# A change to a kernel

A Trainium2 kernel in Tile for eight cores. Each change is traced through the code before it is run; then its result is given, and at the end why.

## The reference

~~~python
import jax, jax.numpy as jnp
from jax import lax
import numpy as np
D_MODEL = 1024
BATCH = 1
SEQ = 2048
DEPTH = 1
GLA_HEADS = 4
GLA_WIDTH = 512
GLA_DV = GLA_WIDTH // GLA_HEADS
GLA_DK = GLA_DV // 2
GLA_KEY = GLA_HEADS * GLA_DK
GATE_RANK = 16
GATE_NORMALIZER = 16.0
GLA_CHUNK = 64
SG_GROUPS = 4
SG_WIDTH = 512
SG_CH = SG_WIDTH // SG_GROUPS
SG_CHUNK = 128
MIX_WIDTH = GLA_WIDTH + SG_WIDTH
D_FF = -(-8 * D_MODEL // (3 * 256)) * 256
NORM_EPS = 1e-5
W_Q = GLA_KEY
W_K = GLA_KEY
W_V = GLA_WIDTH
W_GLR = GATE_RANK
W_GOUT = GLA_WIDTH
W_SU = SG_WIDTH
W_SV = SG_WIDTH
IN_COLS = W_Q + W_K + W_V + W_GLR + W_GOUT + W_SU + W_SV
SPLITS = (W_Q,
          W_Q + W_K,
          W_Q + W_K + W_V,
          W_Q + W_K + W_V + W_GLR,
          W_Q + W_K + W_V + W_GLR + W_GOUT,
          W_Q + W_K + W_V + W_GLR + W_GOUT + W_SU)
kernel_name = "gla_sgu_parallel_hybrid_block"
def rms_norm(x, w):
    xf = x.astype(jnp.float32)
    y = xf * lax.rsqrt(jnp.mean(xf * xf, axis=-1, keepdims=True) + NORM_EPS)
    return (y * w.astype(jnp.float32)).astype(x.dtype)
def layer_norm(x, w, b):
    xf = x.astype(jnp.float32)
    mu = jnp.mean(xf, axis=-1, keepdims=True)
    var = jnp.mean(jnp.square(xf - mu), axis=-1, keepdims=True)
    y = (xf - mu) * lax.rsqrt(var + NORM_EPS)
    return (y * w.astype(jnp.float32) + b.astype(jnp.float32)).astype(x.dtype)
def gla_chunked(q, k, v, log_a):
    B, T, H, DK = q.shape
    DV = v.shape[-1]
    C = GLA_CHUNK
    N = T // C
    def blk(t):
        return t.reshape(B, N, C, H, t.shape[-1])
    q, k, v, log_a = blk(q), blk(k), blk(v), blk(log_a)
    b = jnp.cumsum(log_a, axis=2)
    b_last = b[:, :, -1:]
    q_dec = q * jnp.exp(b)
    k_inv = k * jnp.exp(-b)
    k_end = k * jnp.exp(b_last - b)
    scores = jnp.einsum('bnihd,bnjhd->bnhij', q_dec, k_inv)
    causal = jnp.tril(jnp.ones((C, C), dtype=bool))
    scores = jnp.where(causal, scores, jnp.zeros((), scores.dtype))
    o_intra = jnp.einsum('bnhij,bnjhe->bnihe', scores, v)
    u = jnp.einsum('bnjhd,bnjhe->nbhde', k_end, v)
    decay = jnp.moveaxis(jnp.exp(b_last[:, :, 0]), 1, 0)
    def step(state, inp):
        d, un = inp
        return d[..., None] * state + un, state
    s0 = jnp.zeros((B, H, DK, DV), q.dtype)
    _, s_prev = lax.scan(step, s0, (decay, u))
    o_inter = jnp.einsum('bnihd,nbhde->bnihe', q_dec, s_prev)
    return (o_intra + o_inter).reshape(B, T, H, DV)
def spatial_gate(u, v, ln_w, ln_b, w_s, b_s):
    B, T, G, Cc = v.shape
    N = T // SG_CHUNK
    v = layer_norm(v, ln_w, ln_b).reshape(B, N, SG_CHUNK, G, Cc)
    causal = jnp.tril(jnp.ones((SG_CHUNK, SG_CHUNK), dtype=bool))
    w = jnp.where(causal, w_s, jnp.zeros((), w_s.dtype))
    mixed = jnp.einsum('gts,bnsgc->bntgc', w, v) + jnp.transpose(b_s)[None, None, :, :, None]
    return u * mixed.reshape(B, T, G, Cc)
def setup_float32(seed: int = 0) -> dict:
    key = jax.random.key(0)
    ks = jax.random.split(key, 20)
    f32 = jnp.float32
    def nrm(k, shape, scale):
        return jax.random.normal(k, shape, f32) * scale
    return {
        "x": jax.random.normal(ks[0], (BATCH, SEQ, D_MODEL), f32),
        "norm1_w": 1.0 + nrm(ks[1], (DEPTH, D_MODEL), 0.02),
        "w_in": nrm(ks[2], (DEPTH, D_MODEL, IN_COLS), D_MODEL ** -0.5),
        "w_gate_up": nrm(ks[3], (DEPTH, GATE_RANK, GLA_KEY), GATE_RANK ** -0.5),
        "b_gate_up": nrm(ks[4], (DEPTH, GLA_KEY), 0.1),
        "gla_norm_w": 1.0 + nrm(ks[5], (DEPTH, GLA_DV), 0.02),
        "sg_ln_w": 1.0 + nrm(ks[6], (DEPTH, SG_GROUPS, SG_CH), 0.02),
        "sg_ln_b": nrm(ks[7], (DEPTH, SG_GROUPS, SG_CH), 0.02),
        "sg_w_s": nrm(ks[8], (DEPTH, SG_GROUPS, SG_CHUNK, SG_CHUNK), SG_CHUNK ** -0.5),
        "sg_b_s": 1.0 + nrm(ks[9], (DEPTH, SG_GROUPS, SG_CHUNK), 0.02),
        "w_out": nrm(ks[10], (DEPTH, MIX_WIDTH, D_MODEL), MIX_WIDTH ** -0.5),
        "norm2_w": 1.0 + nrm(ks[11], (DEPTH, D_MODEL), 0.02),
        "w_ffn_gate": nrm(ks[12], (DEPTH, D_MODEL, D_FF), D_MODEL ** -0.5),
        "w_ffn_up": nrm(ks[13], (DEPTH, D_MODEL, D_FF), D_MODEL ** -0.5),
        "w_ffn_down": nrm(ks[14], (DEPTH, D_FF, D_MODEL), D_FF ** -0.5),
        "final_norm_w": 1.0 + nrm(ks[15], (D_MODEL,), 0.02),
    }
def reference_float32(x, norm1_w, w_in, w_gate_up, b_gate_up, gla_norm_w, sg_ln_w, sg_ln_b,
              sg_w_s, sg_b_s, w_out, norm2_w, w_ffn_gate, w_ffn_up, w_ffn_down,
              final_norm_w):
    B, T, _ = x.shape
    f32 = jnp.float32
    h = x
    for l in range(DEPTH):
        n = rms_norm(h, norm1_w[l])
        z = jnp.einsum('btd,dc->btc', n, w_in[l])
        q, k, v, g_lr, g_out, su, sv = jnp.split(z, SPLITS, axis=-1)
        qh = q.reshape(B, T, GLA_HEADS, GLA_DK).astype(f32) * (GLA_DK ** -0.5)
        kh = k.reshape(B, T, GLA_HEADS, GLA_DK).astype(f32)
        vh = v.reshape(B, T, GLA_HEADS, GLA_DV).astype(f32)
        gk = jnp.einsum('btr,rk->btk', g_lr, w_gate_up[l]) + b_gate_up[l]
        log_a = (jax.nn.log_sigmoid(gk.astype(f32)) / GATE_NORMALIZER).reshape(B, T, GLA_HEADS, GLA_DK)
        o = gla_chunked(qh, kh, vh, log_a)
        o = rms_norm(o, gla_norm_w[l]) * jax.nn.silu(g_out.reshape(B, T, GLA_HEADS, GLA_DV).astype(f32))
        o_gla = o.reshape(B, T, GLA_WIDTH).astype(x.dtype)
        su = jax.nn.gelu(su, approximate=False).reshape(B, T, SG_GROUPS, SG_CH)
        sv = jax.nn.gelu(sv, approximate=False).reshape(B, T, SG_GROUPS, SG_CH)
        o_sg = spatial_gate(su, sv, sg_ln_w[l], sg_ln_b[l], sg_w_s[l], sg_b_s[l]).reshape(B, T, SG_WIDTH)
        mix = jnp.concatenate([o_gla, o_sg], axis=-1)
        h = h + jnp.einsum('btc,cd->btd', mix, w_out[l])
        n2 = rms_norm(h, norm2_w[l])
        a = jnp.einsum('btd,df->btf', n2, w_ffn_gate[l])
        bu = jnp.einsum('btd,df->btf', n2, w_ffn_up[l])
        h = h + jnp.einsum('btf,fd->btd', jax.nn.silu(a) * bu, w_ffn_down[l])
    return rms_norm(h, final_norm_w)
_first_inputs = setup_float32
def setup_float32(seed=0):
    import zlib
    import numpy as np
    out = dict(_first_inputs(seed))
    spreads = {}
    factors = {'b_gate_up': 3.391,
     'gla_norm_w': 6.367,
     'sg_ln_w': 8.0,
     'sg_ln_b': 8.0,
     'sg_b_s': 7.039,
     'norm2_w': 4.461,
     'final_norm_w': 2.863}
    for name, (base, spread) in spreads.items():
        noise = np.random.default_rng([zlib.crc32(name.encode()), seed]).standard_normal(out[name].shape)
        drawn = base * np.exp(spread * noise) if base else spread * noise
        out[name] = __import__('jax').numpy.asarray(drawn.astype(out[name].dtype))
    for name, factor in factors.items():
        out[name] = (out[name] * factor).astype(out[name].dtype)
    return out
_narrow_inputs = setup_float32
def setup_float32(seed=0):
    out = dict(_narrow_inputs(seed))
    wider = {'gla_norm_w': 3.64, 'sg_ln_w': 4.49, 'sg_ln_b': 4.52, 'sg_b_s': 3.78, 'final_norm_w': 3.22}
    for name, times in wider.items():
        mean = out[name].mean()
        out[name] = (mean + times * (out[name] - mean)).astype(out[name].dtype)
    return out
_drawn_inputs = setup_float32
def setup_float32(seed=0):
    import zlib
    import numpy as np
    out = dict(_drawn_inputs(seed))
    spreads = {}
    factors = {}
    for name, (base, spread) in spreads.items():
        noise = np.random.default_rng([zlib.crc32(name.encode()), seed]).standard_normal(out[name].shape)
        drawn = base * np.exp(spread * noise) if base else spread * noise
        out[name] = __import__('jax').numpy.asarray(drawn.astype(out[name].dtype))
    for name, factor in factors.items():
        out[name] = (out[name] * factor).astype(out[name].dtype)
    return out
def setup_inputs():
    return {k: jnp.asarray(v).astype(jnp.bfloat16) for k, v in setup_float32(0).items()}
def reference(**inputs):
    out = reference_float32(**{k: v.astype(jnp.float32) for k, v in inputs.items()})
    return jax.tree.map(lambda v: v.astype(jnp.bfloat16), out)
~~~

## The kernel

This version passes the check below. Parts that the changes do not touch are left out, as marked.

~~~python
import numpy as np
import ml_dtypes
import concourse.bass as bass
import concourse.tile as tile
from concourse import libnrt, mybir
BF = mybir.dt.bfloat16
F32 = mybir.dt.float32
ACT = mybir.ActivationFunctionType
ALU = mybir.AluOpType
ENG = mybir.EngineType
GROUPS = [list(range(8))]
P = 128
KD = 8
T = 256
NT = 2
FF = 2816
NF = FF // P
EPS = 1e-5
def input_shard_spec():
    return {"x": (None, ("core_a", "core_b", "hbm"), None)}
def _bf(a):
    return np.ascontiguousarray(a.astype(ml_dtypes.bfloat16))
def kernel(tc, ins, outs):
# ... lines 24 to 31 left out
    V, S, G, PE = nc.vector, nc.scalar, nc.gpsimd, nc.tensor
# ... lines 33 to 37 left out
    with ExitStack() as es:
# ... lines 39 to 45 left out
        def psum(name, tag="mm", bufs=4, dtype=F32, cols=512):
            return ps.tile([P, cols], dtype, name=name, tag=tag, bufs=bufs)
        def route(arm):
            r = arm.logical % 8
            dst = libnrt.logical_to_physical_core_id(arm.logical - r, arm.node_id_4)
            pa = libnrt.PhysicalAddress.from_phys(dst)
            return r, pa, libnrt.get_dma_mask_from_physical(arm.pa.phys, dst)
        def arrivals(arm):
            base = arm.logical - arm.logical % 8
            dst = arm.pa.phys
            return sum(
                bin(libnrt.get_dma_mask_from_physical(libnrt.logical_to_physical_core_id(base + r, arm.node_id_4), dst)).count("1")
                for r in range(1, 8))
        es.enter_context(tc.manual_schedule(engines={ENG.PE, ENG.SP, ENG.DVE, ENG.Activation, ENG.Pool}))
        warm = cp.tile([P, 512], BF, name="warm")
        V.memset(warm[:], 0.0)
        S.preload_act_table_set("natural_log_exp_and_others")
        ident = cp.tile([P, P], BF, name="ident")
        G.memset(ident[:], 0.0)
        G.affine_select(out=ident[:], in_=ident[:], compare_op=ALU.not_equal, fill=1.0, base=0, pattern=[[-1, P]], channel_multiplier=1)
        urecv = gl.tile([P, 8, 256], BF, name="urecv")
        drecv = gl.tile([P, 8, 2], F32, name="drecv")
        xch_cm = tc.collective(replica_groups=GROUPS, shared_outs=[urecv[:], drecv[:]], sems=2)
        xch = xch_cm.__enter__()
        def small(eng, dst, src):
            eng.dma_start(out=dst, in_=src)
        x_sb = gl.tile([P, NT, 1024], BF, name="x_sb")
        vecw = cp.tile([P, 16], BF, name="vecw")
        wf4 = cp.tile([P, 256], BF, name="wf4")
        vecg = cp.tile([P, P], BF, name="vecg")
        wgu = cp.tile([P, 256], BF, name="wgu")
        glt = gl.tile([P, NT, P], BF, name="glt")
        for z in (wgu, vecg, glt):
            V.memset(z[:], 0.0)
        nc.sync.dma_start(out=x_sb[:, 0, :], in_=x[0, 0:P, :])
        nc.sync.dma_start(out=x_sb[:, 1, :], in_=x[0, P:2 * P, :])
        small(nc.scalar, vecw[:, 0:8], ins["norm1_w"][0, :].rearrange("(p k) -> p k", k=KD))
        wqk = wp.tile([P, KD, 512], BF, name="wqk", tag="wA", bufs=5)
# ... lines 84 to 86 left out
        small(nc.gpsimd, vecg[2:3, :], ins["gla_norm_w"][:, :])
        def win_load(t_, lo, n):
            return nc.sync.dma_start(out=t_, in_=w_in[0, :, lo:lo + n].rearrange("(p k) c -> p k c", k=KD))
        def win_half(t_, lo, n, hf):
            return nc.sync.dma_start(out=t_, in_=w_in[0, :, lo:lo + n].rearrange("(p k) c -> p k c", k=KD)[:, hf * 4:hf * 4 + 4, :])
        def wtile(name, n, tag, bufs):
            return wp.tile([P, KD, n], BF, name=name, tag=tag, bufs=bufs)
# ... lines 94 to 103 left out
        smask = cp.tile([P, P], BF, name="smask")
        ws = cp.tile([P, 4, P], BF, name="ws")
        bs_bc = cp.tile([P, 512], BF, name="bs_bc")
        lnb_bc = cp.tile([P, 512], BF, name="lnb_bc")
        lnw_bc = cp.tile([P, 512], BF, name="lnw_bc")
        rmask = cp.tile([P, 8], F32, name="rmask")
        pid = nc.sync.partition_id()
        small(nc.sync, smask[:], smask_d[:, :])
        small(nc.sync, rmask[:], rank_d[bass.ds(pid, 1), :].broadcast_to([P, 8]))
        epsc = cp.tile([P, 1], F32, name="epsc")
        V.memset(epsc[:], EPS)
        win_load(wsu[:, :, 0:256], 1552, 256)
        small(nc.sync, lnw_bc[:], ins["sg_ln_w"][:, :, :].rearrange("o g c -> o (g c)").broadcast_to([P, 512]))
        small(nc.sync, lnb_bc[:], ins["sg_ln_b"][:, :, :].rearrange("o g c -> o (g c)").broadcast_to([P, 512]))
        small(nc.sync, vecw[:, 8:16], ins["norm2_w"][0, :].rearrange("(p k) -> p k", k=KD))
        for a in range(4):
            small(nc.sync, wf4[a * 32:(a + 1) * 32, :], ins["final_norm_w"][a * 256:(a + 1) * 256].rearrange("(o c) -> o c", o=1).broadcast_to([32, 256]))
        small(nc.sync, ws[:], ins["sg_w_s"][0, :, :, :].rearrange("g t s -> t g s"))
        small(nc.sync, bs_bc[:], ins["sg_b_s"][:, :, :].rearrange("o g t -> o (g t)").broadcast_to([P, 512]))
        mhalf = cp.tile([P, 8], F32, name="mhalf")
        V.memset(mhalf[:], -0.5)
        ones_b = cp.tile([P, P], BF, name="ones_b")
        V.memset(ones_b[:], 1.0)
        ones_c = ones_b[:, 0:1]
        qz = gl.tile([P, 2, 2, T], BF, name="qz")
        V.memset(qz[:], 0.0)
        qgz = gl.tile([P, 2, 2, T], BF, name="qgz")
        V.memset(qgz[:], 0.0)
        def mean_eps(tmp, ss, n, scale):
            V.tensor_scalar(tmp[0:ss.shape[0], 0:n], ss, scale, EPS, ALU.mult, ALU.add)
        def rsq(dst, tmp, n):
            G.tensor_tensor(dst, tmp[0:dst.shape[0], 0:n], mhalf[0:dst.shape[0], 0:n], ALU.pow)
        def rstd_of(dst, ss, n, scale):
            tmp = sp.tile([P, 8], F32, name="ms", tag="ms")
            mean_eps(tmp, ss, n, scale)
            rsq(dst, tmp, n)
        def diag(col):
            hi = sp.tile([P, P], BF, name="dgh", tag="dgh")
            lo = sp.tile([P, P], BF, name="dgl", tag="dgl")
            V.tensor_scalar(hi[:], ident[:], col, None, ALU.mult)
            V.scalar_tensor_tensor(lo[:], ident[:], col, hi[:], ALU.mult, ALU.subtract)
            return hi, lo
        def row_mm(r_ps, t, dg):
            for i, part in enumerate(dg):
                PE.matmul(r_ps[:, t * P:(t + 1) * P], ones_b[:], part[:], start=(i == 0 and t == 0), stop=(i == 1), skip_group_check=True)
        def feat(dst_ps, w, src, c0, j):
            for k in range(KD):
                PE.matmul(dst_ps[:, j * T:(j + 1) * T], w[:, k, c0:c0 + P], src[:, k, :], start=(k == 0), stop=(k == KD - 1))
        def tok(dst_ps, w, src, t):
            for k in range(KD):
                PE.matmul(dst_ps[:], src[:, k, t * P:(t + 1) * P], w[:, k, :], start=(k == 0), stop=(k == KD - 1))
        wm_ps = psum("wm_ps")
        for i in range(5):
            PE.matmul(wm_ps[:], warm[:, 0:P], warm[:], start=True, stop=True)
        vT = cp.tile([P, 32], F32, name="vT")
        V.tensor_copy(vT[:, 0:8], vecw[:, 0:8])
        nT = ap.tile([P, KD, T], BF, name="nT", tag="nT", bufs=1)
        xT = gl.tile([P, KD, T], BF, name="xT")
        ss1 = cp.tile([P, NT], F32, name="ss1")
        rs1 = cp.tile([P, NT], F32, name="rs1")
        pts = []
        for t in range(NT):
            if t == 0:
                pt = [ps.tile([P, 4, P], BF, name="xT_ps", tag="tr", bufs=2) for _ in range(2)]
                where = [(k // 4, k % 4) for k in range(KD)]
            else:
                pt = [ps.tile([P, 4, P], BF, name="xT_ps", tag="o", bufs=2) for _ in range(2)]
                pt.append(ps.tile([P, 4, P], BF, name="xT_ps", tag="mm", bufs=4))
                where = [(0, 0), (0, 1), (0, 2), (0, 3), (1, 0), (1, 1), (2, 0), (2, 1)]
            if t == 1:
                PE.matmul(wm_ps[:], warm[:, 0:P], warm[:], start=True, stop=True)
            for k in range(KD):
                PE.transpose(pt[where[k][0]][:, where[k][1], :], x_sb[:, t, k:1024:KD], ident[:])
            pts.append(pt)
            junk = sp.tile([P, 1024], BF, name="junk", tag="junk", bufs=1)
            S.activation(junk[:], x_sb[:, t, :], ACT.Square, accum_out=ss1[:, t:t + 1])
            if t == 1:
                ms1 = sp.tile([P, 8], F32, name="ms", tag="ms")
            for hf in range(2):
                ksl = slice(hf * 4, hf * 4 + 4)
                if t == 1 and hf == 1:
                    for k in range(4, 6):
# ... lines 186 to 191 left out
                V.tensor_tensor(nT[:, ksl, t * P:(t + 1) * P], pt[hf][:],
                                vT[:, hf * 4:hf * 4 + 4].unsqueeze(2).broadcast_to([P, 4, P]), ALU.mult)
        for hf in range(2):
            S.copy(xT[:, hf * 4:hf * 4 + 4, 0:P], pts[0][hf][:])
# ... lines 196 to 199 left out
        rmb = cp.tile([P, 8], F32, name="rmb")
        zero8 = cp.tile([P, 8], F32, name="zero8")
        V.memset(zero8[:], 0.0)
        glr_ps = psum("glr_ps")
        def k_mm(m, ks, c0, n):
            for k in ks:
                PE.matmul(k_ps[:, m * T + c0:m * T + c0 + n], wqk[:, k, 256 + m * P:256 + (m + 1) * P], nT[:, k, c0:c0 + n],
                          start=(m == 0 and k == 0 and c0 == 0), stop=(k == KD - 1), skip_group_check=True)
        for t in range(NT):
            for m in range(2):
                k_mm(m, range(4), t * P, P)
            for k in range(KD):
                PE.matmul(glr_ps[:, t * 16:(t + 1) * 16], nT[:, k, t * P:(t + 1) * P], wglr[:, k, :], start=(k == 0), stop=(k == KD - 1), skip_group_check=True)
        V.tensor_tensor(glt[:, :, 0:16], glr_ps[:, 0:32].rearrange("p (t c) -> p t c", t=NT), rs1[:].unsqueeze(2).broadcast_to([P, NT, 16]), ALU.mult)
        k_mm(0, range(4, KD), 0, T)
        vg_ps = ps.tile([P, 1024], BF, name="vg_ps", tag="tr", bufs=2)
# ... lines 216 to 218 left out
        glr = gl.tile([P, T], BF, name="glr")
# ... lines 220 to 229 left out
        R1 = gl.tile([P, T], F32, name="R1")
        nTs = gl.tile([P, KD, T], BF, name="nTs")
        R1b = R1[:].unsqueeze(1).broadcast_to([P, 2, T])
        za = gl.tile([P, 2, T], F32, name="za")
        zm = gl.tile([P, 2, T], F32, name="zm", tag="zm", bufs=1)
        B = gl.tile([P, 2, T], F32, name="B")
        bt = gl.tile([P, 3, 2], F32, name="bt")
        DD = gl.tile([P, 3, 2], F32, name="DD")
        ekt = gl.tile([P, 2, T], BF, name="ekt")
        ktot = gl.tile([P, 2, T], BF, name="ktot")
        k_sb = gl.tile([P, 2, T], BF, name="k_sb")
        v_sb = gl.tile([P, NT, 512], BF, name="v_sb")
        for m in range(2):
            S.activation(za[:, m, :], gk[m][:, 0:T], ACT.Abs, bias=vT[:, 8 + m:9 + m])
            V.tensor_scalar(zm[:, m, :], gk[m][:, 0:T], vT[:, 8 + m:9 + m], 0.0, ALU.add, ALU.min)
        for m in range(2):
            S.activation(za[:, m, :], za[:, m, :], ACT.Exp, scale=-1.0)
# ... lines 247 to 251 left out
        V.tensor_copy(R1[:], r1_ps[:, 0:T])
        G.tensor_tensor(nTs[:], nT[:], R1[:].unsqueeze(1).broadcast_to([P, KD, T]), ALU.mult)
        for m in range(2):
            V.tensor_tensor_scan(B[:, m, :], zm[:, m, :], za[:, m, :], 0.0, ALU.add, ALU.subtract)
# ... lines 256 to 258 left out
        dsend = gl.tile([P, 2], F32, name="dsend")
        V.tensor_copy(dsend[:], bt[:, 2, :])
        inc2 = xch.remote_dma_broadcast_einops(drecv[:], dsend[:], remote_sem=xch.sems[0], repeat="R p f -> S p R f")
        V.tensor_tensor(bt[:, 1, :], bt[:, 2, :], bt[:, 0, :], ALU.subtract)
        S.activation(DD[:], bt[:], ACT.Exp)
# ... lines 264 to 268 left out
        for k in range(KD):
            if k == 4:
                kT = gl.tile([P, NT, 256], BF, name="kT")
                kt_ps = ps.tile([P, NT, 256], BF, name="kt_ps", tag="tr", bufs=2)
# ... lines 273 to 277 left out
        Bl = gl.tile([P, 2, 4, 64], F32, name="Bl", tag="zm", bufs=1)
        B4 = B[:].rearrange("p m (c j) -> p m c j", j=64)
        V.tensor_copy(Bl[:, :, 0, :], B4[:, :, 0, :])
        for m in range(2):
            V.tensor_tensor(Bl[:, m, 1:4, :], B4[:, m, 1:4, :], B4[:, m, 0:3, 63:64].broadcast_to([P, 3, 64]), ALU.subtract)
        Bl2 = Bl[:].rearrange("p m c j -> p m (c j)")
        en = gl.tile([P, 2, T], BF, name="en")
        S.activation(en[:], Bl2, ACT.Exp, scale=-1.0 / 16)
        V.tensor_copy(kT[:], kt_ps[:])
        q_sb = gl.tile([P, 2, T], BF, name="q_sb")
# ... lines 288 to 291 left out
        def sv_mm(t, ks):
            for k in ks:
                PE.matmul(sv_pss[t][:], nTs[:, k, t * P:(t + 1) * P], wsv[:, k, :], start=(k == 0), stop=(k == KD - 1))
# ... lines 295 to 302 left out
        u0 = gl.tile([P, 256], F32, name="u0")
        S.copy(u0[:], ut[0][:, 0:256])
        ep = gl.tile([P, 2, T], BF, name="ep")
        S.activation(ep[:], Bl2, ACT.Exp, scale=1.0 / 16)
        V.tensor_scalar(rmb[:], rmask[:], 1e4, -1e4, ALU.mult, ALU.add)
        kinv = gl.tile([P, 2, T], BF, name="kinv")
        V.tensor_tensor(kinv[:], k_sb[:], en[:], ALU.mult)
        usend = gl.tile([P, 256], BF, name="usend")
        for m in range(2):
            ucopy = V.scalar_tensor_tensor(usend[:, m * P:(m + 1) * P], u0[:, m * P:(m + 1) * P], DD[:, 1, m:m + 1], ut[1][:, m * P:(m + 1) * P], ALU.mult, ALU.add)
        kend = gl.tile([P, 4, P], BF, name="kend")
        kv4 = kinv[:].rearrange("p m (t c j) -> p (m t) c j", c=2, j=64)
        ep4 = ep[:].rearrange("p m (t c j) -> p (m t) c j", c=2, j=64)
        G.tensor_copy(kend[:, :, 64:P], kv4[:, :, 1, :])
        inc = xch.remote_dma_broadcast_einops(urecv[:], usend[:], remote_sem=xch.sems[1], repeat="R p f -> S p R f")
        xch.wait_inc(xch.sems[0], inc2, acquire=[drecv[:]])
        Lm = gl.tile([P, 2, 8], F32, name="Lm")
        Lc = gl.tile([P, 2, 8], F32, name="Lc")
        W = gl.tile([P, 2, 8], F32, name="W")
        V.tensor_tensor(Lm[:], drecv[:].rearrange("p r m -> p m r"), rmask[:].unsqueeze(1).broadcast_to([P, 2, 8]), ALU.mult)
        V.tensor_tensor(qz[0:64, 0, :, :], q_sb[0:64, :, :], ep[0:64, :, :], ALU.mult)
        for m in range(2):
            V.tensor_tensor_scan(Lc[:, m, :], Lm[:, m, :], zero8[:], 0.0, ALU.add, ALU.subtract)
        V.tensor_tensor(qz[64:128, 1, :, :], q_sb[64:128, :, :], ep[64:128, :, :], ALU.mult)
        V.scalar_tensor_tensor(Lm[:], Lc[:], -1.0, rmb[:].unsqueeze(1).broadcast_to([P, 2, 8]), ALU.mult, ALU.add)
        for m in range(2):
            S.activation(W[:, m, :], Lm[:, m, :], ACT.Exp, bias=Lc[:, m, 7:8])
        V.tensor_tensor(kend[:, :, 0:64], kv4[:, :, 0, :], ep4[:, :, 0, 63:64].broadcast_to([P, 4, 64]), ALU.mult)
        def decayed_q(h):
            hs = slice(h * 64, h * 64 + 64)
            src = qz[hs, h, :, :].rearrange("p m (t c j) -> p (m t) c j", c=2, j=64)
            dst = qgz[hs, h, :, :].rearrange("p m (t c j) -> p (m t) c j", c=2, j=64)
            G.tensor_copy(dst[:, :, 0, :], src[:, :, 0, :])
            G.tensor_tensor(dst[:, :, 1, :], src[:, :, 1, :], ep4[hs, :, 0, 63:64].broadcast_to([64, 4, 64]), ALU.mult)
        for h in range(2):
            decayed_q(h)
        xch.wait_inc(xch.sems[1], inc, acquire=[urecv[:]])
        xch_cm.__exit__(None, None, None)
        held = win_load(wsu[:, :, 256:512], 1808, 256)
        tc.add_manual_dep(held.ins, ucopy.ins.name, mybir.DependencyInfo(mybir.DependencyClass.Sync, mybir.DependencyReason.DATA))
        wgo = wtile("wgo", 512, "wA", 5)
        win_load(wgo[:], 1040, 512)
        wo = wp.tile([P, KD, 1024], BF, name="wo", tag="wo", bufs=1)
        for hf in (1, 0):
            nc.sync.dma_start(out=wo[:, hf * 4:hf * 4 + 4, :], in_=w_out[0, hf * 512:(hf + 1) * 512, :].rearrange("(k p) c -> p k c", p=P))
        fgroups = [(i * 512, 512) for i in range(5)] + [(2560, 256)]
        wgt, wut = [], []
        for gi, (lo, n) in enumerate(fgroups):
            for w, lst, nm in ((w_g, wgt, "wg"), (w_u, wut, "wu")):
                a = wtile(f"{nm}{gi}", 512, "wB", 6)[:, :, 0:n]
                nc.sync.dma_start(out=a, in_=w[0, :, lo:lo + n].rearrange("(p k) c -> p k c", k=KD))
                lst.append(a)
        wdt = []
        for gi, (lo, n) in enumerate(fgroups):
            d = wp.tile([P, 4, 1024], BF, name=f"wd{gi}", tag="wA", bufs=5) if gi < 5 else wp.tile([P, KD, 1024], BF, name="wd5", tag="wo", bufs=1)
            nc.sync.dma_start(out=d[:, 0:n // P, :], in_=w_d[0, lo:lo + n, :].rearrange("(k p) c -> p k c", p=P))
            wdt.append(d)
        uw = gl.tile([P, 7, 256], BF, name="uw")
        sinb = gl.tile([P, NT, 256], BF, name="sinb")
        for m, E in ((1, G), (0, V)):
            E.tensor_tensor(uw[:, :, m * P:(m + 1) * P], urecv[:, 0:7, m * P:(m + 1) * P], W[:, m, 0:7].unsqueeze(2).broadcast_to([P, 7, P]), ALU.mult)
            msl = slice(m * P, (m + 1) * P)
            E.tensor_tensor(uw[:, 0:3, m * P:(m + 1) * P], uw[:, 0:3, m * P:(m + 1) * P], uw[:, 3:6, m * P:(m + 1) * P], ALU.add)
            E.tensor_tensor(uw[:, 0:2, msl], uw[:, 0:2, msl], uw[:, 2:7:4, msl], ALU.add)
            E.tensor_tensor(sinb[:, 0, msl], uw[:, 0, msl], uw[:, 1, msl], ALU.add)
        vh = gl.tile([P, NT, 512], BF, name="vh")
        vn = gl.tile([P, NT, 512], BF, name="vn")
        sT = gl.tile([P, NT, 4, P], BF, name="sT")
        svs = []
        for t in range(NT):
            sv_mm(t, range(2, KD) if t == 0 else range(KD))
            sv = sp.tile([P, 512], BF, name="sv", tag="sv")
            S.activation(sv[:], sv_pss[t][:], ACT.Gelu)
# ... lines 376 to 387 left out
        for t in range(NT):
            st6 = sp.tile([P, 4, 6], F32, name="st6", tag="st6")
            mv = sp.tile([P, 4, 2], F32, name="mv", tag="mv")
# ... lines 391 to 394 left out
            rs = sp.tile([P, 4], F32, name="rs_ln", tag="rs_ln")
# ... lines 396 to 398 left out
        for t in range(NT):
            V.tensor_tensor(sT[:, t, :, :], s_pss[t][:].rearrange("p (h i) -> p h i", h=4),
                            smask[:].unsqueeze(1).broadcast_to([P, 4, P]), ALU.mult)
        su = gl.tile([P, 4, T], BF, name="su")
        su_pss = [psum("su_ps")]
        for i in range(2):
            feat(su_pss[0], wsu, nTs, i * P, i)
        wt_ps = ps.tile([P, 4, P], BF, name="wt_ps", tag="tr", bufs=2)
        for g in range(4):
            PE.transpose(wt_ps[:, g, :], ws[:, g, :], ident[:])
        wsT = cp.tile([P, 4, P], BF, name="wsT")
# ... lines 410 to 413 left out
        for t in range(NT):
            nb = sp.tile([P, 4], F32, name="nb", tag="nb")
            V.scalar_tensor_tensor(nb[:], mvs[t][:, :, 0], -1.0, rss[t][:], ALU.mult, ALU.mult)
            nbs.append(nb)
        for g in range(4):
            V.tensor_scalar(vn[:, 0, g * P:(g + 1) * P], svs[0][:, g * P:(g + 1) * P], rss[0][:, g:g + 1], nbs[0][:, g:g + 1], ALU.mult, ALU.add)
        G.tensor_tensor(za[:, 0, :].rearrange("p (m c) -> p m c", m=2), sinb[:, 0, :].rearrange("p (m c) -> p m c", m=2),
                        DD[:, 0, :].unsqueeze(2).broadcast_to([P, 2, P]), ALU.mult)
        G.tensor_tensor(sinb[:, 1, :], za[:, 0, :], u0[:], ALU.add)
        for j in range(2):
# ... lines 424 to 427 left out
        V.tensor_copy(vT[:, 11:19], vecw[:, 8:16])
        V.tensor_tensor(wsT[:], wt_ps[:], smask[:].unsqueeze(1).broadcast_to([P, 4, P]), ALU.mult)
        for t in range(NT):
            V.tensor_tensor(vn[:, t, :], vn[:, t, :], lnw_bc[:], ALU.mult)
            V.tensor_tensor(vh[:, t, :], vn[:, t, :], lnb_bc[:], ALU.add)
        sgo = gl.tile([P, NT, 512], BF, name="sgo")
        mixT = gl.tile([P, KD, T], BF, name="mixT")
        ops_ = [psum("o_ps", tag="o", bufs=2) for t in range(NT)]
        def o_mm(t):
            o_ps = ops_[t]
            for hd in range(4):
                m, h = hd // 2, hd % 2
                osl = o_ps[:, hd * P:(hd + 1) * P]
                PE.matmul(osl, sT[:, t, hd, :], v_sb[:, t, hd * P:(hd + 1) * P], start=(hd == 0), stop=False, skip_group_check=True)
                PE.matmul(osl, qgz[:, h, m, t * P:(t + 1) * P], sinb[:, t, m * P:(m + 1) * P], start=False, stop=(hd == 3), skip_group_check=True)
        def mix_mm(t):
            mx_ps = psum("mx_ps")
            for g in range(4):
                gsl = slice(g * P, (g + 1) * P)
                PE.matmul(mx_ps[:, gsl], vh[:, t, gsl], wsT[:, g, :], start=True, stop=True, skip_group_check=True)
            mb = sp.tile([P, 512], BF, name="mb", tag="og")
            V.tensor_tensor(mb[:], mx_ps[:], bs_bc[:], ALU.add)
            V.tensor_tensor(mixT[:, 4:8, t * P:(t + 1) * P], mb[:].rearrange("p (g t) -> p g t", g=4), su[:, :, t * P:(t + 1) * P], ALU.mult)
        ogs, dos, sos = [], [], []
        go_ps = [None, None]
        for t in range(NT):
# ... lines 454 to 456 left out
            if t == 0:
                o_mm(0)
                o_mm(1)
                for u in range(NT):
                    so = sp.tile([P, 4], F32, name="so", tag="so")
                    jk = sp.tile([P, P], BF, name="jk", tag="jk")
# ... lines 463 to 468 left out
        for t in range(NT):
            ro = sp.tile([P, 4], F32, name="ro", tag="ro")
            rstd_of(ro[:], sos[t][:], 4, 1.0 / P)
            ros.append(ro)
            if t == 0:
                og = sp.tile([P, 512], BF, name="og", tag="og")
                V.tensor_tensor(og[:], ops_[0][:], sgo[:, 0, :], ALU.mult)
                ogs.append(og)
        for t in range(NT):
            do = sp.tile([P, 4, P], BF, name="do", tag="do")
            V.tensor_tensor(do[:], ident[:].unsqueeze(1).broadcast_to([P, 4, P]), ros[t][:].unsqueeze(2).broadcast_to([P, 4, P]), ALU.mult)
            dos.append(do)
            if t == 0:
                og = sp.tile([P, 512], BF, name="og", tag="og")
                V.tensor_tensor(og[:], ops_[1][:], sgo[:, 1, :], ALU.mult)
                ogs.append(og)
        def normed_o(t):
            ot_ps = ps.tile([P, 4, P], F32, name="ot_ps", tag="tr", bufs=2)
            for hd in range(4):
                PE.matmul(ot_ps[:, hd, :], ogs[t][:, hd * P:(hd + 1) * P], dos[t][:, hd, :], start=True, stop=True, skip_group_check=True)
            V.tensor_scalar(mixT[:, 0:4, t * P:(t + 1) * P], ot_ps[:], vT[:, 10:11], None, ALU.mult)
        hps = []
        for ks in (range(4, 8), range(4)):
            for j in range(4):
                if ks[0] == 4:
                    hps.append(psum("h_ps"))
                    if j >= 2:
                        normed_o(j - 2)
                for i in range(2):
                    d0 = j * 2 + i
                    for k in ks:
                        PE.matmul(hps[j][:, i * T:(i + 1) * T], wo[:, k, d0:1024:KD], mixT[:, k, :], start=(k == 4 and i == 0), stop=(k == 3), skip_group_check=True)
        hT = ap.tile([P, KD, T], F32, name="hT")
        n2T = ap.tile([P, KD, T], BF, name="n2T", tag="nT", bufs=1)
        sq2 = gl.tile([P, KD, T], BF, name="sq2")
        for j in range(4):
            jsl = slice(j * 2, j * 2 + 2)
            V.tensor_tensor(hT[:, jsl, :], hps[j][:].rearrange("p (i t) -> p i t", i=2), xT[:, jsl, :], ALU.add)
            k = j * 2
            V.tensor_scalar(n2T[:, k, :], hT[:, k, :], vT[:, 11 + k:12 + k], None, ALU.mult)
            S.activation(n2T[:, k + 1, :], hT[:, k + 1, :], ACT.Copy, scale=vT[:, 12 + k:13 + k])
            S.activation(sq2[:, jsl, :], hT[:, jsl, :], ACT.Square)
        S.preload_act_table_set("sqrt_and_others")
        acc2 = cp.tile([P, T], BF, name="acc2")
        V.tensor_tensor(sq2[:, 0:2, :], sq2[:, 0:2, :], sq2[:, 2:4, :], ALU.add)
        V.tensor_tensor(sq2[:, 4:6, :], sq2[:, 4:6, :], sq2[:, 6:8, :], ALU.add)
        V.tensor_tensor(sq2[:, 0:2, :], sq2[:, 0:2, :], sq2[:, 4:6, :], ALU.add)
        V.tensor_tensor(acc2[:], sq2[:, 0, :], sq2[:, 1, :], ALU.add)
        def gate_up(dst, w, fp, ks):
            for i in range(2):
                f = fp * 2 + i
                for k in ks:
                    PE.matmul(dst[:, i * T:(i + 1) * T], w[f // 4][:, k, (f % 4) * P:(f % 4) * P + P], n2T[:, k, :],
                              start=(k == 0 and i == 0), stop=(k == KD - 1), skip_group_check=True)
        ab = [(psum("a_ps"), psum("b_ps"))]
        for ks in (range(6), range(6, 8)):
            gate_up(ab[0][0], wgt, 0, ks)
            gate_up(ab[0][1], wut, 0, ks)
        gl_cm.__exit__(None, None, None)
        fp_ = es.enter_context(tc.sbuf_pool(name="ffn", bufs=1, reuse_waits="tile"))
        gT = fp_.tile([P, NF, T], BF, name="gT")
        R2 = fp_.tile([P, T], F32, name="R2")
        R2b = R2[:].unsqueeze(1).broadcast_to([P, 2, T])
        pieces = [(0, 128), (128, 80), (208, 48)]
        ev = [fp_.tile([P, 8, (n + 31) // 32, 256], BF, name=f"every{i}") for i, (_, n) in enumerate(pieces)]
        for e in ev:
            G.memset(e[:], 0.0)
        yhs = [fp_.tile([P, KD, P], BF, name=f"yh{i}") for i in range(2)]
        for i in range(2):
            G.memset(yhs[i][:], 0.0)
        sqa = fp_.tile([P, P], F32, name="sqa")
        wdp = [None] * 6
        def regroup(E, f):
            g, i = f // 4, f % 4
            if wdp[g] is None:
                wdp[g] = wtile(f"wdp{g}", 512, "wB", 6)[:].rearrange("p k c -> p (k c)").rearrange("p (f c) -> p f c", f=4)
            o = wdp[g][:, i, :].rearrange("p (d c) -> p d c", d=KD)
            src = wdt[g][:, i, :].rearrange("p (c d) -> p d c", d=KD)
            if E is S:
                S.copy(o, src)
            else:
                E.tensor_copy(o, src)
        moves = {8: [(G, 0), (S, 1), (S, 2), (V, 3)], 9: [(G, 4), (S, 5), (S, 6), (V, 7)], 10: [(G, 8), (S, 9), (S, 10), (V, 11)]}
        moves_d = [[(G, 14), (S, 12), (V, 13)], [(S, 15)], [(G, 18), (V, 16), (S, 17)], [(S, 19)], [(V, 20)], [(S, 21)], [], []]
        r2_ps = psum("r2_ps", tag="tr", bufs=2)
        for fp in range(NF // 2):
            if fp == 1:
                PE.matmul(r2_ps[:, 0:T], ones_b[:], acc2[:], start=True, stop=True)
                S.activation(R2[:], r2_ps[:, 0:T], ACT.Sqrt, scale=1.0 / 1024, bias=epsc[:])
                S.preload_act_table_set("silu_and_others")
                V.reciprocal(R2[:], R2[:])
            if fp:
                ab.append((psum("a_ps"), psum("b_ps")))
                gate_up(ab[fp][0], wgt, fp, range(KD))
                gate_up(ab[fp][1], wut, fp, range(KD))
            a_ps, b_ps = ab[fp]
            if fp == 0:
                continue
            for q in ((0, 1) if fp == 1 else (fp,)):
                a_ps, b_ps = ab[q]
                ar = fp_.tile([P, 2, T], F32, name="ar", tag="ar", bufs=2)
                V.tensor_tensor(ar[:], a_ps[:].rearrange("p (i t) -> p i t", i=2), R2b, ALU.mult)
                sl = fp_.tile([P, 2, T], BF, name="sl", tag="sl", bufs=2)
                S.activation(sl[:], ar[:], ACT.Silu)
                br = fp_.tile([P, 2, T], F32, name="br", tag="br", bufs=2)
                V.tensor_tensor(br[:], b_ps[:].rearrange("p (i t) -> p i t", i=2), R2b, ALU.mult)
                V.tensor_tensor(gT[:, q * 2:q * 2 + 2, :], br[:], sl[:], ALU.mult)
            for E, f in moves.get(fp, ()):
                regroup(E, f)
        S.preload_act_table_set("sqrt_and_others")
        with tc.collective(replica_groups=GROUPS, shared_outs=[e[:] for e in ev], sems=7) as cc:
            class Piece:
                def __init__(self, pi):
                    self.pi = pi
                    self.lo, self.n = pieces[pi]
                    self.nb = (self.n + 31) // 32
                    self.w = self.nb * 32
                    self.y = [psum("y_ps", tag="o", bufs=2) if i % 2 == 0 else psum("y_ps") for i in range(4)]
                    self.yh = yhs[pi % 2]
                    self.last = pi == len(pieces) - 1
                    self.Z = fp_.tile([P, 4, 256], BF, name="Z", tag="Z", bufs=2)
                    self.acc4 = fp_.tile([P, 4, 4, 32], BF, name="acc4", tag="acc4", bufs=1)
                    self.sq4 = [fp_.tile([P, 4, 4, 32], BF, name="sq4", tag=f"sq4{i}", bufs=1) for i in range(2)]
                def ysl(self, d):
                    return self.y[d % 4][:, (d // 4) * P:(d // 4) * P + self.n]
                def mm(self, d, fs):
                    for f in fs:
                        lhs = wdt[f // 4][:, f % 4, d:1024:KD] if self.pi == 0 else wdp[f // 4][:, f % 4, d * P:(d + 1) * P]
                        PE.matmul(self.ysl(d), lhs, gT[:, f, self.lo:self.lo + self.n],
                                  start=(f == 0 and d < 4), stop=(f == NF - 1), skip_group_check=True)
                def rep4(self, t):
                    return t.rearrange("p (b j) -> p b j", j=32).unsqueeze(2).broadcast_to([P, self.nb, 4, 32])
                def turn(self, d):
                    V.transpose(self.Z[:, 0:self.nb, d:256:KD], self.yh[:, d, 0:self.w].rearrange("p (b j) -> p b j", j=32))
                def evac(self, d):
                    n, w = self.n, self.w
                    V.tensor_tensor(self.yh[:, d, 0:n], self.ysl(d), hT[:, d, self.lo:self.lo + n], ALU.add)
                    y4 = self.rep4(self.yh[:, d, 0:w])
                    if d == KD - 1:
                        V.tensor_tensor(self.sq4[1][:, 0:self.nb], y4, y4, ALU.mult)
                    elif d == KD - 2:
                        V.tensor_tensor(self.acc4[:, 0:self.nb], self.rep4(sqa[:, 0:w]), self.rep4(self.sq[:, 0:w]), ALU.add)
                        S.activation(self.sq4[0][:, 0:self.nb], y4, ACT.Square)
                    elif d == 0:
                        S.activation(sqa[:, 0:w], self.yh[:, d, 0:w], ACT.Square)
                    else:
                        if d > 1:
                            V.tensor_tensor(sqa[:, 0:w], sqa[:, 0:w], self.sq[:, 0:w], ALU.add)
                        self.sq = fp_.tile([P, P], F32, name="sq", tag="sq", bufs=2)
                        S.activation(self.sq[:, 0:w], self.yh[:, d, 0:w], ACT.Square)
                    self.turn(d)
                    if d == KD - 1:
                        V.tensor_tensor(self.Z[:, 0:self.nb], self.Z[:, 0:self.nb], wf4[:].unsqueeze(1).broadcast_to([P, self.nb, 256]), ALU.mult)
                def finish(self):
                    n, pi, lo, nb = self.n, self.pi, self.lo, self.nb
                    ss = psum("ss_ps", tag="tr", bufs=2)
                    for b in range(nb):
                        for i, part in enumerate((self.acc4, *self.sq4)):
                            PE.matmul(ss[:, b:b + 1], part[:, b].rearrange("p a j -> p (a j)"), ones_c, start=(i == 0 and b == 0), stop=(i == 2), skip_group_check=True)
                    rsf = fp_.tile([P, 4], F32, name="rsf", tag="rsf", bufs=2)
                    fin = ev[pi][:, 0]
                    S.activation(rsf[:, 0:nb], ss[:, 0:nb], ACT.Sqrt, scale=1.0 / 1024, bias=epsc[:])
                    V.reciprocal(rsf[:, 0:nb], rsf[:, 0:nb])
                    for b in range(nb):
                        if b != 1:
                            V.tensor_scalar(fin[:, b, :], self.Z[:, b, :], rsf[:, b:b + 1], None, ALU.mult)
                        else:
                            S.activation(fin[:, b, :], self.Z[:, b, :], ACT.Copy, scale=rsf[:, b:b + 1])
                    e = ev[pi]
                    if self.last:
                        land = [[(slice(0, 64), 0, 1)], [(slice(64, P), 0, 1)], [(slice(a * 32, a * 32 + 16), 1, 2) for a in range(4)]]
                    elif n % 32:
                        land = [[(slice(0, P), 0, nb - 1)], [(slice(a * 32, a * 32 + 16), nb - 1, nb) for a in range(4)]]
                    else:
                        land = [[(slice(0, P), 0, 2)], [(slice(0, P), 2, nb)]]
                    for arm in tc.SwitchCoreId([ENG.Pool], n=128):
                        r, pa, mask = route(arm)
                        if r == 0:
                            cc.wait_entry_barrier(synchronizes=[e[:]])
                            for i, parts in enumerate(land):
                                cc.wait_inc(cc.sems[2 * pi + i], len(parts) * arrivals(arm), acquire=[e[p, 1:8, b0:b1, :] for p, b0, b1 in parts])
                        else:
                            for i, parts in enumerate(land):
                                for p, b0, b1 in parts:
                                    cc.remote_dma(e[p, r, b0:b1, :], fin[p, b0:b1, :], remote_sem=cc.sems[2 * pi + i],
                                                  pid=pa.pnc, routing_id=pa.rid, dma_engine_mask=mask)
                    orow = out[0].rearrange("(r t) (a c) -> t a r c", r=8, a=4)
                    for b in range(nb):
                        t0 = lo + 32 * b
                        m = min(32, lo + n - t0)
                        for a in range(4):
                            nc.sync.dma_start(out=orow[t0:t0 + m, a, :, :], in_=e[a * 32:a * 32 + m, :, b, :])
            prev = None
            for pi in range(len(pieces)):
                pc = Piece(pi)
                if pi == 0:
                    for d in range(2):
                        pc.mm(d, range(NF - 2))
                for d in range(KD):
                    pc.mm(d, range(NF - 2, NF) if pi == 0 and d < 2 else range(NF))
                    if prev is not None and d == pi - 1:
                        prev.finish()
                    pc.evac(d)
                    if pi == 0:
                        for E, f in moves_d[d]:
                            regroup(E, f)
                prev = pc
            prev.finish()
~~~

## The check

Each version is built for the chip and then run in the instruction-level simulator with its race detector on. The run must end, and the outputs must be finite and agree with the reference within bounds. A version can fail by a data race, a semaphore race, a deadlock, NaN or inf, wrong values, a read of memory that it has not written, or a refusal by the build. The simulator fills memory that was never written with NaN and refuses most reads of bytes that still belong to an earlier tile. Tile gives a tile its slot at its first write; tiles of one tag take their slots in the order in which the code first writes them, while other ready work may be reordered; a deadlock over slots is found when the kernel is built. The race detector takes semaphore waits and drains, with what follows from them, as order. Queue order serves between TensorE's matmuls and transposes, except in the row-tile case below; on another engine it does not order a compute instruction's write after an earlier compute instruction's read, whatever the distance. It also counts as data races, when nothing orders them, two engines on one PSUM bank and 32-partition quadrant, reads included; two matmuls from different row tiles of one tiling mode into one bank and quadrant; and two Pool instructions in which different Q7 cores both read or both write the same 16 partitions, the cores being counted from each operand's start partition. A wait on an engine's compute instruction covers its earlier compute instructions. Most reads of SBUF or PSUM bytes last written under another tensor's name are refused, padding included.

## Change 1, to the kernel above

~~~diff
--- before.py
+++ after.py
@@ -530,9 +530,7 @@
         R2 = fp_.tile([P, T], F32, name="R2")
         R2b = R2[:].unsqueeze(1).broadcast_to([P, 2, T])
         pieces = [(0, 128), (128, 80), (208, 48)]
-        ev = [fp_.tile([P, 8, (n + 31) // 32, 256], BF, name=f"every{i}") for i, (_, n) in enumerate(pieces)]
-        for e in ev:
-            G.memset(e[:], 0.0)
+        ev = [nc.dram_tensor(f"gathered{i}", [7, n, 1024], BF) for i, (_, n) in enumerate(pieces)]
         yhs = [fp_.tile([P, KD, P], BF, name=f"yh{i}") for i in range(2)]
         for i in range(2):
             G.memset(yhs[i][:], 0.0)
@@ -576,7 +574,7 @@
             for E, f in moves.get(fp, ()):
                 regroup(E, f)
         S.preload_act_table_set("sqrt_and_others")
-        with tc.collective(replica_groups=GROUPS, shared_outs=[e[:] for e in ev], sems=7) as cc:
+        with tc.collective(replica_groups=GROUPS, shared_outs=[e[:, :, :] for e in ev], sems=7) as cc:
             class Piece:
                 def __init__(self, pi):
                     self.pi = pi
@@ -626,7 +624,7 @@
                         for i, part in enumerate((self.acc4, *self.sq4)):
                             PE.matmul(ss[:, b:b + 1], part[:, b].rearrange("p a j -> p (a j)"), ones_c, start=(i == 0 and b == 0), stop=(i == 2), skip_group_check=True)
                     rsf = fp_.tile([P, 4], F32, name="rsf", tag="rsf", bufs=2)
-                    fin = ev[pi][:, 0]
+                    fin = fp_.tile([P, 4, 256], BF, name="fin", tag="fin", bufs=2)
                     S.activation(rsf[:, 0:nb], ss[:, 0:nb], ACT.Sqrt, scale=1.0 / 1024, bias=epsc[:])
                     V.reciprocal(rsf[:, 0:nb], rsf[:, 0:nb])
                     for b in range(nb):
@@ -636,28 +634,34 @@
                             S.activation(fin[:, b, :], self.Z[:, b, :], ACT.Copy, scale=rsf[:, b:b + 1])
                     e = ev[pi]
                     if self.last:
-                        land = [[(slice(0, 64), 0, 1)], [(slice(64, P), 0, 1)], [(slice(a * 32, a * 32 + 16), 1, 2) for a in range(4)]]
+                        land = [(0, 16, 0, 1), (16, 16, 0, 1), (32, 16, 1, 1)]
                     elif n % 32:
-                        land = [[(slice(0, P), 0, nb - 1)], [(slice(a * 32, a * 32 + 16), nb - 1, nb) for a in range(4)]]
+                        land = [(0, 32, 0, nb - 1), (n - 16, 16, nb - 1, 1)]
                     else:
-                        land = [[(slice(0, P), 0, 2)], [(slice(0, P), 2, nb)]]
+                        land = [(0, 32, 0, 2), (64, 32, 2, nb - 2)]
                     for arm in tc.SwitchCoreId([ENG.Pool], n=128):
                         r, pa, mask = route(arm)
                         if r == 0:
-                            cc.wait_entry_barrier(synchronizes=[e[:]])
-                            for i, parts in enumerate(land):
-                                cc.wait_inc(cc.sems[2 * pi + i], len(parts) * arrivals(arm), acquire=[e[p, 1:8, b0:b1, :] for p, b0, b1 in parts])
+                            cc.wait_entry_barrier(synchronizes=[e[:, :, :]])
+                            for i, (t0, m, _, k) in enumerate(land):
+                                cc.wait_inc(cc.sems[2 * pi + i], 4 * arrivals(arm), acquire=[e[:, t0:t0 + m * k, :]])
                         else:
-                            for i, parts in enumerate(land):
-                                for p, b0, b1 in parts:
-                                    cc.remote_dma(e[p, r, b0:b1, :], fin[p, b0:b1, :], remote_sem=cc.sems[2 * pi + i],
+                            for i, (t0, m, b0, k) in enumerate(land):
+                                j0 = t0 % 32
+                                for a in range(4):
+                                    cc.remote_dma(e[r - 1, t0:t0 + m * k, a * 256:(a + 1) * 256].rearrange("(b j) c -> j b c", j=m),
+                                                  fin[a * 32 + j0:a * 32 + j0 + m, b0:b0 + k, :], remote_sem=cc.sems[2 * pi + i],
                                                   pid=pa.pnc, routing_id=pa.rid, dma_engine_mask=mask)
-                    orow = out[0].rearrange("(r t) (a c) -> t a r c", r=8, a=4)
                     for b in range(nb):
                         t0 = lo + 32 * b
-                        m = min(32, lo + n - t0)
-                        for a in range(4):
-                            nc.sync.dma_start(out=orow[t0:t0 + m, a, :, :], in_=e[a * 32:a * 32 + m, :, b, :])
+                        if t0 + 32 <= lo + n:
+                            nc.sync.dma_start(out=out[0].rearrange("t (a c) -> a t c", a=4)[:, t0:t0 + 32, :], in_=fin[:, b, :])
+                        else:
+                            for a in range(4):
+                                nc.sync.dma_start(out=out[0, t0:t0 + 16, a * 256:(a + 1) * 256], in_=fin[a * 32:a * 32 + 16, b, :])
+                    orow = out[0].rearrange("(r t) c -> r t c", r=8)
+                    for t0, m, _, k in land:
+                        nc.sync.dma_start(out=orow[1:8, lo + t0:lo + t0 + m * k, :], in_=e[:, t0:t0 + m * k, :])
             prev = None
             for pi in range(len(pieces)):
                 pc = Piece(pi)
~~~

### Trace

1. The diff, hunk by hunk.
   - `ev`: three SBUF tiles `every{i}`, zeroed by `G.memset`, become DRAM tensors `gathered{i}` of shapes [7,128,1024], [7,80,1024], [7,48,1024]. The memsets go.
   - `shared_outs` now names those DRAM tensors. `sems=7` is kept.
   - `fin` was `ev[pi][:, 0]`. It is now a tile [P,4,256] BF, tag `fin`, `bufs=2`.
   - `land` changes from partition slices to tuples (t0, m, b0, k). The waits become `4 * arrivals(arm)`, and the senders issue four `remote_dma` per entry into `e[r - 1, ...]`.
   - The output stores split in two: the core's own rows from `fin`, and rows of ranks 1 to 7 from `e`.

2. Do the tuples cover every token of each piece?
   - Piece 0 (n=128, nb=4): (0,32,0,2) gives tokens 0:64 and (64,32,2,2) gives 64:128.
   - Piece 1 (n=80, nb=3): (0,32,0,2) gives 0:64 and (64,16,2,1) gives 64:80.
   - Piece 2 (n=48, nb=2): 0:16, 16:32 and 32:48.
   Nothing is missed or doubled.

3. Do the remote shapes agree?
   - Piece 0, first entry: the destination `e[r - 1, 0:64, a*256:(a+1)*256]` with j=32 is [32,2,256]. The source `fin[a*32:a*32+32, 0:2, :]` is [32,2,256].
   - Piece 1, last entry: t0=64, j0=0, destination [16,1,256], source `fin[a*32:a*32+16, 2:3, :]`.
   - Piece 2, second entry: t0=16, j0=16, source `fin[a*32+16:a*32+32, 0:1, :]`. Its highest partition slice ends at 96+32=128.
   Token 32b+j sits at partition a*32+j, block b, which matches the old layout. `r - 1` runs 0 to 6 over seven rows. Partitions step only through dim 0 on the SBUF side.

4. Do the semaphore counts meet? Indices 2*pi+i are 0,1 then 2,3 then 4,5,6, so seven semaphores with no sharing. Each sender issues four transfers per entry, and the wait is `4 * arrivals(arm)`, where `arrivals` sums the mask bits over r=1..7. The old code used `len(parts)`, equal to 4 for its four-slice entries. The count is consistent, and the sixteen-partition transfer size is unchanged for those entries.

5. Is `fin` fully written before it is read? For b in 0..nb-1 the loop writes all 128 partitions of `fin[:, b, :]` from `Z`. `Z[:, 0:nb]` is filled from `yh` by eight `turn` calls, and `yh` is zeroed first, so its padding columns are written too. The remote reads and own-row stores stay within those blocks. This closes.

6. Does piece 2 overwrite piece 0's `fin` while a remote read is pending? With `bufs=2`, the tiles of pieces 0 and 2 share a slot. Piece 2's `V.tensor_scalar` therefore has to follow both the `nc.sync` stores and the remote DMAs that read piece 0's `fin`. Before the change each piece had its own `fin`, so this dependence is new. The remote reads are Pool instructions inside the same context with `fin` as an operand, so they are among the accessors whose completion gates the slot. How their sending side signals completion is not printed, so a small doubt stays without a fault shown.

7. Is the own-row store legal? For a full block it pairs `out[0].rearrange("t (a c) -> a t c", a=4)[:, t0:t0+32, :]`, shape [4,32,256], with `fin[:, b, :]`, shape [128,256]. Row a*32+j on one side is (a, j) on the other, so the element order is right and both hold 32768 elements. The SBUF side takes partitions from dim 0 alone. Whether the builder accepts differing ranks is not settled by the printed lines. Half blocks use [16,256] on both sides. Piece 1's last block starts at lo+64=192 and ends at 208; piece 2's starts at 240 and ends at 256. These rows are correct on core 0.

8. Who writes the bytes of `gathered{i}` before they are read?
   - On rank 0: senders r=1..7 fill rows 0..6, all tokens and all four column quarters. The Pool arm waits and acquires `e[:, t0:t0 + m * k, :]`, and the SP store of the same slice follows.
   - On rank r=1..7: the arm takes the `else` branch. `route` computes `dst` from `arm.logical - r`, the group's rank 0, so every `remote_dma` goes there. No line writes the local `gathered{i}` on these cores.
   Is the reading store confined to rank 0? `for arm in tc.SwitchCoreId([ENG.Pool], n=128)` switches Pool only. The loop `for t0, m, _, k in land: nc.sync.dma_start(out=orow[1:8, ...], in_=e[:, t0:t0 + m * k, :])` stands outside it on SP, so all eight cores execute it.

9. What did the removed block do about that? The old store also ran on all cores and read `e[..., :, b, :]` with ranks 0..7. On cores 1 to 7 the ranks 1..7 part had been zeroed by `G.memset(e[:], 0.0)`, so the read was of written, finite bytes. The diff removes that and puts no write in its place.
   Concretely, on core 3, piece 0, first entry: SP reads `gathered0[0:7, 0:64, :]`, 7*64*1024 elements, none ever written there, and copies them to `out` rows of ranks 1..7. A DRAM tensor made by `nc.dram_tensor` has no initial contents given in the code. The simulator holds NaN in it, and the check counts a read of unwritten memory as a failure.

10. Could that read be harmless because only rank 0's `out` matters? Core 3's `out` was zeros in those rows before, so those values can hardly have been compared with the reference. That would spare a value check on core 3, but not the rule on unwritten reads. NaN in that core's output is the alternative sign of the same fault.

11. Remaining place: is the DRAM landing itself ordered? The Trainium skill's DMA page says that the full completion increment means all data has landed. Rank 0's wait for the full `4 * arrivals` precedes its SP store through the acquired slice. The entry barrier still names `e` per piece.

12. Weighing. Coverage, counts and shapes on rank 0 hold. The slot reuse of `fin` and the differing ranks in the own-row store are uncertain but show no fault. The fault met on every schedule is the SP store on cores 1 to 7 from a `gathered{i}` that no line writes there, first reached in piece 0. The forecast is a refused read of unwritten memory. The chance of a pass rests on that copy being tolerated on cores whose result is unused.

Verdict before the run: it reads memory that it has not written, or goes out of bounds (chance of passing: 38 in 100).

### Result

The version produced NaN or inf.

~~~text
concourse.bass_interp.WorkerFailure: Worker process crashed during simulation: 2 (exit code 1), 5 (exit code 1), 7 (exit code 1), 8 (exit code 1)
Worker 2 raised bass_rust.NonfiniteError: gathered0 has 458752 nan elements, 100%
(The other workers' errors are in this exception's `raised`, and on stderr.)
~~~

## Trying a fix

Step 9 found it: the message's `gathered0`, 458752 elements and 100% are its 7*64*1024 never-written elements, read by the unconditional SP store on a core outside rank 0. The repair supplies the lost initial write, since only rank 0 receives data while every core stores `out`.

~~~diff
--- before.py
+++ after.py
@@ -535,4 +535,7 @@
         for i in range(2):
             G.memset(yhs[i][:], 0.0)
+        for e, (_, n) in zip(ev, pieces):
+            for r in range(7):
+                nc.sync.dma_start(out=e[r, :, :], in_=yhs[0][0:n, :, :].rearrange("p k c -> p (k c)"))
         sqa = fp_.tile([P, P], F32, name="sqa")
         wdp = [None] * 6
~~~

Each `gathered{i}` gets zeros in all seven rows and n tokens before the collective opens, from the zeroed `yhs[0]`, whose 8*128 columns match 1024. No SBUF is added. The collective's opening, whose `shared_outs` names `e`, should order the zeros before remote landings, as it did for the memsets. Risks are that this order may not hold for DRAM tensors filled by DMA, and that a fault in the landings or in the reuse of `fin` was hidden. Chance of passing: 70 in 100.

The patched version passed the check.

The pass confirms that the patch cures the fault for the simulator (it was not run on a chip): every core gets defined zeros again, as with the old memsets. It gives up some freedom: twenty-one more writes join SP's queue, and the first write of `yhs[0]` in `evac` must wait for them. Rank 0 needs no zeros, since its peers fill every row. That the collective's opening orders these zeros was not tested alone.

## Why change 1 failed

The deciding rule is the check's: the simulator fills never-written memory with NaN. `cc.wait_inc` stands in rank 0's arm, and the join pads the other arms up to its count, so on the other cores the stores are released with nothing landed. Before the change `G.memset(e[:], 0.0)` protected the same rows.

On a chip (not run) cores 1 to 7 would copy leftover HBM bytes into `out` rows that held only zeros before, and nothing in the code keeps those bytes finite.

The trace in hindsight. Steps 8 and 9 decided it. Step 8 is false in "The Pool arm waits and acquires": `cc.wait_inc` by default executes nothing itself and gates later accesses of the acquired buffer. Step 12's "refused read of unwritten memory" appeared as a NonfiniteError on the NaN filler, and its hope that the copy is tolerated is settled: it is not. The patched version keeps the shared `fin` slot of step 6 and the differing ranks of step 7, both left open as a guess, and passes, which settles them for the build and simulator only.

To carry over. When a zeroed gather buffer is replaced by one that only remote senders fill, list for every core who writes it, and check whether the store that reads it lies outside the per-core switch.
